# A change to a kernel

A Trainium2 kernel in Tile for eight cores. Each change is traced through the code before it is run; then its result is given, and at the end why.

## The inputs

From the reference program:

~~~python
D_MODEL = 2048
BATCH = 1
SEQ = 256
DEPTH = 2
HEAD_DIM = 64
N_Q_HEADS = 16
N_KV_HEADS = 4
Q_PER_KV = N_Q_HEADS // N_KV_HEADS
ATTN_WIDTH = N_Q_HEADS * HEAD_DIM
KV_WIDTH = N_KV_HEADS * HEAD_DIM
WINDOW = 128
BLOCK = 128
ROPE_THETA = 10000.0
SGU_GROUPS = 8
SGU_GROUP_DIM = 128
SGU_WIDTH = SGU_GROUPS * SGU_GROUP_DIM
CHUNK = 128
N_BRANCHES = 2
D_FF = ((-(-8 * D_MODEL // 3) + 255) // 256) * 256
IN_WIDTH = ATTN_WIDTH + 2 * KV_WIDTH + 2 * SGU_WIDTH + N_BRANCHES * D_MODEL
EPS = 1e-6
kernel_name = "hybrid_gated_swa_sgu_block"
_drawn_inputs = setup_float32
def setup_float32(seed: int = 0) -> dict:
    key = jax.random.key(0)
    ks = jax.random.split(key, 17)
    D = D_MODEL
    def nrm(k, shape, scale):
        return jax.random.normal(k, shape, jnp.float32) * scale
    return {
        "x": nrm(ks[0], (BATCH, SEQ, D), 1.0),
        "mix_norm": 1.0 + nrm(ks[1], (DEPTH, D), 0.02),
        "w_in": nrm(ks[2], (DEPTH, D, IN_WIDTH), D ** -0.5),
        "q_norm": 1.0 + nrm(ks[3], (DEPTH, HEAD_DIM), 0.02),
        "k_norm": 1.0 + nrm(ks[4], (DEPTH, HEAD_DIM), 0.02),
        "sinks": nrm(ks[5], (DEPTH, N_Q_HEADS), 0.5),
        "sgu_ln_g": 1.0 + nrm(ks[6], (DEPTH, SGU_WIDTH), 0.02),
        "sgu_ln_b": nrm(ks[7], (DEPTH, SGU_WIDTH), 0.02),
        "w_spatial": nrm(ks[8], (DEPTH, SGU_GROUPS, CHUNK, CHUNK), 0.5 * CHUNK ** -0.5),
        "b_spatial": 1.0 + nrm(ks[9], (DEPTH, SGU_GROUPS, CHUNK), 0.02),
        "w_attn_branch": nrm(ks[10], (DEPTH, ATTN_WIDTH, D), ATTN_WIDTH ** -0.5),
        "w_sgu_branch": nrm(ks[11], (DEPTH, SGU_WIDTH, D), SGU_WIDTH ** -0.5),
        "w_out": nrm(ks[12], (DEPTH, D, D), D ** -0.5),
        "ffn_norm": 1.0 + nrm(ks[13], (DEPTH, D), 0.02),
        "w_gate": nrm(ks[14], (DEPTH, D, D_FF), D ** -0.5),
        "w_up": nrm(ks[15], (DEPTH, D, D_FF), D ** -0.5),
        "w_down": nrm(ks[16], (DEPTH, D_FF, D), D_FF ** -0.5),
    }
def setup_float32(seed=0):
    import zlib
    import numpy as np
    out = dict(_drawn_inputs(seed))
    spreads = {}
    factors = {'mix_norm': 4.044,
     'q_norm': 8.0,
     'k_norm': 8.0,
     'sinks': 197.044,
     'sgu_ln_g': 24.456,
     'sgu_ln_b': 24.146,
     'b_spatial': 5.525,
     'ffn_norm': 10.292}
    for name, (base, spread) in spreads.items():
        noise = np.random.default_rng([zlib.crc32(name.encode()), seed]).standard_normal(out[name].shape)
        drawn = base * np.exp(spread * noise) if base else spread * noise
        out[name] = __import__('jax').numpy.asarray(drawn.astype(out[name].dtype))
    for name, factor in factors.items():
        out[name] = (out[name] * factor).astype(out[name].dtype)
    return out
def setup_inputs():
    return {k: jnp.asarray(v).astype(jnp.bfloat16) for k, v in setup_float32(0).items()}
~~~

## The kernel

This version passes the check below.

~~~python
import math
import re
import numpy as np
import ml_dtypes
import concourse.bass as bass
from concourse import mybir
A3 = ("core_a", "core_b", "hbm")
BF = mybir.dt.bfloat16
F32 = mybir.dt.float32
I32 = mybir.dt.int32
U16 = mybir.dt.uint16
ALU = mybir.AluOpType
AF = mybir.ActivationFunctionType
AX = mybir.AxisListType
EPS = 1e-6
ALL = [list(range(8))]
GELU_C = math.sqrt(0.044715)
GELU_K = math.sqrt(2.0 / math.pi)
FFCH = ((0, 384), (384, 320))
def input_shard_spec():
    return {
        "sgu_ln_g": (None, A3),
        "sgu_ln_b": (None, A3),
        "w_spatial": (None, A3, None, None),
        "b_spatial": (None, A3, None),
        "sinks": (None, A3),
        "ffn_norm": (None, A3),
        "w_attn_branch": (None, None, A3),
        "w_sgu_branch": (None, None, A3),
        "w_out": (None, None, A3),
        "w_gate": (None, None, A3),
        "w_up": (None, None, A3),
        "w_down": (None, A3, None),
    }
def _tables():
    pos = np.arange(256, dtype=np.float32)
    inv = np.power(np.float32(10000.0), -np.arange(0, 64, 2, dtype=np.float32) / np.float32(64)).astype(np.float32)
    ang = pos[:, None] * inv[None, :]
    c, s = np.cos(ang), np.sin(ang)
    cos = np.concatenate([c, c], axis=1).astype(np.float32)
    sin = np.concatenate([-s, s], axis=1).astype(np.float32)
    q = np.arange(128)[:, None]
    k = np.arange(128)[None, :]
    cur = np.where(k <= q, 0.0, -1e30)
    prev = np.where(k > q, 0.0, -1e30)
    rope = 8.0 * np.concatenate([cos.reshape(2, 128, 64), sin.reshape(2, 128, 64)], axis=2).astype(np.float32)
    rope = np.ascontiguousarray(rope.transpose(1, 0, 2)).reshape(128, 256).view(ml_dtypes.bfloat16)
    bf = ml_dtypes.bfloat16
    return np.concatenate([np.eye(128).astype(bf), rope, prev.astype(bf), cur.astype(bf)], axis=1)
def kernel(tc, ins, outs):
    nc = tc.nc
    out = outs[0]
    consts_d = nc.inline_tensor(_tables().view(np.uint16), name="c_tables")
    V, S, G, T = nc.vector, nc.scalar, nc.gpsimd, nc.tensor
    SYNC = mybir.DependencyInfo(mybir.DependencyClass.Sync, mybir.DependencyReason.DATA)
    with tc.sbuf_pool(name="wp", bufs=1) as wp, tc.sbuf_pool(name="cp", bufs=1) as cp, \
            tc.sbuf_pool(name="xp", bufs=1) as xp, tc.sbuf_pool(name="sp", bufs=1) as sp, \
            tc.sbuf_pool(name="s2", bufs=1) as sq2, \
            tc.psum_pool(name="pb", bufs=4) as pb, tc.psum_pool(name="pt", bufs=4) as pt:
        pid = nc.sync.partition_id()
        pidg = nc.gpsimd.partition_id()
        chain = []
        pace = [3.5]
        def wload(o, i):
            d = nc.sync.dma_start(out=o, in_=i)
            shape = i.shape
            us = 2.0 * float(np.prod(shape)) / 333e3 * (2 if shape[-1] < 256 else 1)
            ahead = 0.0
            for e, t in reversed(chain):
                ahead += t
                if ahead >= pace[0]:
                    tc.add_manual_dep(d.ins, e.ins.name, SYNC, reason="pace")
                    break
            chain.append((d, us))
            return d
        mhalf = cp.tile([128, 3], F32, name="mhalf")
        G.memset(mhalf[:], -0.5)
        consts = cp.tile([128, 896], U16, name="consts")
        S.dma_start(out=consts[:, 0:128], in_=consts_d[:, 0:128])
        g0r = cp.tile([16, 128], BF, name="g0r")
        S.dma_start(out=g0r[:], in_=ins["mix_norm"][0, :].rearrange("(t p) -> t p", p=128))
        gcr = cp.tile([6, 128], BF, name="gcr")
        xt = []
        for h in range(2):
            t = xp.tile([128, 2048], BF, name=f"xt{h}")
            wload(t[:], ins["x"][0, 128 * h:128 * h + 128, :])
            xt.append(t)
        ident = consts[:, 0:128].bitcast(BF)
        rope = consts[:, 128:640].bitcast(F32).rearrange("p (h c) -> p h c", h=2)
        mask_b = consts[:, 640:896].bitcast(BF)
        mask_a = consts[:, 768:896].bitcast(BF)
        def bload(src, shape, name, q=G):
            n = int(np.prod(shape))
            t = cp.tile([128, n], BF, name=name)
            q.dma_start(out=t[:], in_=src.partition_broadcast(128))
            if len(shape) == 1:
                return t
            return [t[:, i * shape[1]:(i + 1) * shape[1]] for i in range(shape[0])]
        qw = bload(ins["q_norm"][:, :].flatten(), (2, 64), "qw")
        kw = bload(ins["k_norm"][:, :].flatten(), (2, 64), "kw")
        lg, lb, snk = [], [], []
        w_sp = cp.tile([128, 2, 128], BF, name="w_sp")
        bs = cp.tile([128, 2], BF, name="bs")
        def load_tables():
            nc.sync.dma_start(out=consts[:, 128:640], in_=consts_d[:, 128:640])
        def load_small():
            snk.extend(bload(ins["sinks"][:, :].flatten(), (2, 2), "snk", nc.sync))
            nc.sync.dma_start(out=w_sp[:], in_=ins["w_spatial"][:, 0].rearrange("l i j -> i l j"))
            lg.extend(bload(ins["sgu_ln_g"][:, :].flatten(), (2, 128), "lg", nc.sync))
            lb.extend(bload(ins["sgu_ln_b"][:, :].flatten(), (2, 128), "lb", nc.sync))
            nc.sync.dma_start(out=gcr[0:4, :], in_=ins["ffn_norm"][:, :].rearrange("l (t p) -> (l t) p", p=128))
            nc.sync.dma_start(out=gcr[4:6, :], in_=ins["mix_norm"][1, bass.ds(pid * 256, 256)].rearrange("(t p) -> t p", p=128))
            nc.sync.dma_start(out=bs[:], in_=ins["b_spatial"][:, 0, :].rearrange("l i -> i l"))
        wd5 = wp.tile([128, 2048], BF, name="wd_5")
        V.memset(wd5[64:128, :], 0.0)
        hTt = [sp.tile([128, 6, 128], BF, name=f"hT{h}") for h in range(2)]
        for h in range(2):
            V.memset(hTt[h][64:128, 5, :], 0.0)
        wsT = []
        W = {}
        def load_mix(l):
            wi = ins["w_in"][l].rearrange("(t p) c -> p t c", p=128)
            w1 = [wp.tile([128, 8, 512], BF, name=f"w1_{kh}") for kh in range(2)]
            qkv = ((0, 128, pid * 128), (128, 64, (pid // 2) * 64 + 1024), (192, 64, (pid // 2) * 64 + 1280))
            uv = ((256, 128, pid * 128 + 1536), (384, 128, pid * 128 + 2560))
            for part in (qkv, uv):
                for q in range(4):
                    for c, n, src in part:
                        wload(w1[q // 2][:, 4 * (q % 2):4 * (q % 2) + 4, c:c + n], wi[:, 4 * q:4 * q + 4, bass.ds(src, n)])
                    if l == 0 and part is qkv and q == 0:
                        load_tables()
                    if l == 0 and part is uv and q == 0:
                        load_small()
                if l == 0 and part is qkv:
                    nc.sync.dma_start(out=consts[:, 640:896], in_=consts_d[:, 640:896])
            wg = []
            for kh in range(2):
                t = wp.tile([128, 8, 512], BF, name=f"wg_{kh}")
                for q in range(4):
                    kq, kd = slice(8 * kh + 2 * q, 8 * kh + 2 * q + 2), slice(2 * q, 2 * q + 2)
                    wload(t[:, kd, 0:256], wi[:, kq, bass.ds(pid * 256 + 3584, 256)])
                    wload(t[:, kd, 256:512], wi[:, kq, bass.ds(pid * 256 + 5632, 256)])
                wg.append(t)
            wa = wp.tile([128, 8, 256], BF, name="wa")
            for q in range(3):
                ks = slice(3 * q, min(3 * q + 3, 8))
                wload(wa[:, ks], ins["w_attn_branch"][l].rearrange("(t p) c -> p t c", p=128)[:, ks])
            ws = wp.tile([128, 8, 256], BF, name="ws")
            for q in range(3):
                ks = slice(3 * q, min(3 * q + 3, 8))
                wload(ws[:, ks], ins["w_sgu_branch"][l].rearrange("(t p) c -> p t c", p=128)[:, ks])
            wo = []
            wov = ins["w_out"][l].rearrange("(t p) c -> p t c", p=128)
            for kh in range(2):
                t = wp.tile([128, 8, 256], BF, name=f"wo_{kh}")
                for q in range(3):
                    k0, k1 = 3 * q, min(3 * q + 3, 8)
                    wload(t[:, k0:k1], wov[:, 8 * kh + k0:8 * kh + k1, :])
                wo.append(t)
            W[l] = dict(w1=w1, wg=wg, wa=wa, ws=ws, wo=wo)
        def load_gu(l):
            wgt, wup = [], []
            gv = ins["w_gate"][l].rearrange("(t p) c -> p t c", p=128)
            uv = ins["w_up"][l].rearrange("(t p) c -> p t c", p=128)
            for q in range(4):
                t = wp.tile([128, 4, 704], BF, name=f"wgt_{q}")
                u = wp.tile([128, 4, 704], BF, name=f"wup_{q}")
                for z in range(4):
                    wload(t[:, z], gv[:, 4 * q + z, :])
                    wload(u[:, z], uv[:, 4 * q + z, :])
                wgt.append(t)
                wup.append(u)
            W[l].update(wgt=wgt, wup=wup)
        def load_down(l):
            wd = [wp.tile([128, 2048], BF, name=f"wd_{q}") for q in range(5)] + [wd5]
            for z in range(2):
                for q in range(6):
                    n = 128 if q < 5 else 64
                    zs = slice(1024 * z, 1024 * z + 1024)
                    wload(wd[q][0:n, zs], ins["w_down"][l, 128 * q:128 * q + n, zs])
            W[l].update(wd=wd)
        def rms(ssq, tag):
            m = sp.tile([128, 1], F32, name="m_" + tag)
            G.tensor_scalar(m[:], ssq, 1.0 / 2048.0, EPS, ALU.mult, ALU.add)
            r = sp.tile([128, 1], F32, name="r_" + tag)
            G.tensor_tensor(r[:], m[:], mhalf[:, 0:1], ALU.pow)
            return m, r
        e1s = [xp.tile([128, 2, 128], BF, name=f"e1s{h}") for h in range(2)]
        e1d = [xp.tile([128, 8, 2, 128], BF, name=f"e1d{h}") for h in range(2)]
        e2s = [xp.tile([128, 2, 128], BF, name=f"e2s{h}") for h in range(2)]
        e2d = [xp.tile([128, 8, 2, 128], BF, name=f"e2d{h}") for h in range(2)]
        e3s = [xp.tile([128, 264], BF, name=f"e3s{h}") for h in range(2)]
        e3d = [xp.tile([128, 8, 264], BF, name=f"e3d{h}") for h in range(2)]
        e4s = xt
        e4d = e1d
        e5s = [xp.tile([128, 264], BF, name=f"e5s{h}") for h in range(2)]
        e5d = [xp.tile([128, 8, 264], BF, name=f"e5d{h}") for h in range(2)]
        shared = [t[:].bitcast(U16) if t.shape[-1] == 264 else t[:] for d in (e1d, e2d, e3d, e5d) for t in d]
        with tc.collective(replica_groups=ALL, shared_outs=shared, sems=28) as cc:
            sems = list(cc.sems)
            for h in range(2):
                G.memset(e3s[h][:], 0.0)
                G.memset(e5s[h][:], 0.0)
            g0p = pt.tile([128, 16], BF, name="ptr")
            T.transpose(g0p[:], g0r[:], ident[0:16, 0:16])
            g0 = cp.tile([128, 16], F32, name="g0")
            V.tensor_copy(g0[:], g0p[:])
            x_own = []
            mr0 = []
            load_mix(0)
            pace[0] = 2.2
            load_gu(0)
            load_down(0)
            ssq0 = []
            for h in range(2):
                sq = e2d[h][:].rearrange("p r a f -> p (r a f)")
                ssq = sp.tile([128, 1], F32, name=f"ssq0{h}")
                S.activation(sq, xt[h][:], AF.Square, accum_out=ssq[:])
                ssq0.append(ssq)
                t = xp.tile([128, 256], F32, name=f"xown{h}")
                G.tensor_copy(t[:], xt[h][:, bass.ds(pidg * 256, 256)])
                x_own.append(t)
            for h in range(2):
                for q in range(4):
                    p = pt.tile([128, 4, 128], BF, name="ptr")
                    for j in range(4):
                        k = 4 * q + j
                        T.transpose(p[:, j, :], xt[h][:, 128 * k:128 * k + 128], ident)
                    if h and q > 1:
                        for j in range(4):
                            S.activation(e5d[h][:, (4 * q + j) // 2, 128 * (j % 2):128 * (j % 2) + 128], p[:, j, :], AF.Copy,
                                         scale=g0[:, 4 * q + j:4 * q + j + 1])
                        continue
                    V.tensor_tensor(e5d[h][:, 2 * q:2 * q + 2, 0:256].rearrange("p a (b c) -> p a b c", b=2), p[:].rearrange("p (a b) c -> p a b c", a=2),
                                    g0[:, 4 * q:4 * q + 4].rearrange("p (a b) -> p a b", a=2).unsqueeze(3).broadcast_to([128, 2, 2, 128]), ALU.mult)
            nsnk, CT, ST, bsf = [], [], [], []
            gcol = cp.tile([128, 6], F32, name="gcol")
            tril = cp.tile([128, 128], BF, name="tril")
            bsft = cp.tile([128, 2], F32, name="bsft")
            def small_consts(l):
                if l == 0:
                    G.tensor_copy(bsft[:], bs[:])
                t = cp.tile([128, 2], F32, name=f"nsnk{l}")
                G.tensor_scalar(t[:], snk[l], -1.0, None, ALU.mult)
                nsnk.append(t)
                bsf.append(bsft[:, l:l + 1])
            def rope_tables(l):
                cl, sl = [], []
                for h in range(2):
                    ct = cp.tile([128, 3, 64], F32, name=f"ct{h}")
                    st = cp.tile([128, 3, 64], F32, name=f"st{h}")
                    for j0, n, w in ((0, 2, qw[l]), (2, 1, kw[l])):
                        bc = lambda a: a.unsqueeze(1).broadcast_to([128, n, a.shape[-1]])
                        G.tensor_tensor(ct[:, j0:j0 + n, :], bc(rope[:, h, 0:64]), bc(w), ALU.mult)
                        G.tensor_tensor(st[:, j0:j0 + n, 0:32], bc(rope[:, h, 64:96]), bc(w[:, 32:64]), ALU.mult)
                        G.tensor_tensor(st[:, j0:j0 + n, 32:64], bc(rope[:, h, 96:128]), bc(w[:, 0:32]), ALU.mult)
                    cl.append(ct)
                    sl.append(st)
                CT.append(cl)
                ST.append(sl)
            def spatial_mask(l):
                wm = sp.tile([128, 128], BF, name="wspm")
                if l == 0:
                    G.tensor_scalar(tril[:], mask_a, -1.0, None, ALU.is_ge)
                G.tensor_tensor(wm[:], w_sp[:, l, :], tril[:], ALU.mult)
                return wm
            def spatial(l, wm):
                p = pt.tile([128, 128], BF, name="ptr")
                T.transpose(p[:], wm[:], ident)
                t = cp.tile([128, 128], BF, name=f"wsT{l}")
                S.activation(t[:], p[:], AF.Copy)
                wsT.append(t)
            def exchange(dst, src, h, **kw):
                recv = sems.pop(0)
                inc = cc.remote_dma_broadcast_einops(dst, src, remote_sem=recv, **kw)
                cc.wait_inc(recv, inc, acquire=[dst])
            def norm_columns():
                p = pt.tile([128, 6], BF, name="ptr")
                T.transpose(p[:], gcr[:], ident[0:6, 0:6])
                V.tensor_copy(gcol[:], p[:])
            def x_ready(h, j0, es, ed, add):
                xg = sp.tile([128, 256], BF, name=f"xgn{h}")
                V.tensor_tensor(xg[:], x_own[h][:], add, ALU.add)
                sq = sp.tile([128, 256], BF, name="sqn")
                S.activation(sq[:], xg[:], AF.Square, accum_out=es[h][:, 256:258].bitcast(F32))
                V.tensor_tensor(x_own[h][:], x_own[h][:], add, ALU.add)
                yield
                p = pt.tile([128, 2, 128], BF, name="ptr")
                for j in range(2):
                    T.transpose(p[:, j, :], xg[:, 128 * j:128 * j + 128], ident)
                V.tensor_tensor(es[h][:, 0:256].rearrange("p (a b) -> p a b", a=2), p[:],
                                gcol[:, j0:j0 + 2].unsqueeze(2).broadcast_to([128, 2, 128]), ALU.mult)
                exchange(ed[h][:].bitcast(U16), es[h][:].bitcast(U16), h, repeat="R p f -> S p R f")
            def norm_stat(ed, h, tag):
                s = sp.tile([128, 1], F32, name="ss_" + tag)
                v = ed[h][:, :, 256:258].bitcast(F32).rearrange("p a b -> p (a b)")
                V.tensor_reduce(s[:], v, AX.X, ALU.add)
                return rms(s[:], tag)
            st = {}
            def xk(h, k):
                return e5d[h][:, k // 2, 128 * (k % 2):128 * (k % 2) + 128]
            def s1(l, h):
                w = W[l]["w1"]
                p = pb.tile([128, 256], F32, name="pbig")
                d = st[l, h] = dict(p=p)
                for k in range(16):
                    T.matmul(p[:], lhsT=xk(h, k), rhs=w[k // 8][:, k % 8, 0:256], start=k == 0, stop=k == 15)
                    if k % 4 == 3:
                        yield
                    if k == 7:
                        m, r = mr0[h] if l == 0 else norm_stat(e5d, h, f"a{h}")
                        d["r"] = r
                        sq = d["sq"] = sp.tile([128, 3, 65], F32, name=f"sqk{h}")
                        G.tensor_scalar(sq[:, :, 64], m[:].broadcast_to([128, 3]), 64.0 * EPS, None, ALU.mult)
                        d["rc"] = sp.tile([128, 1], F32, name=f"rc{h}")
                        G.tensor_scalar(d["rc"][:], r[:], GELU_C, None, ALU.mult)
                        d["hr"] = sp.tile([128, 1], F32, name=f"hr{h}")
                        G.tensor_scalar(d["hr"][:], r[:], 0.5, None, ALU.mult)
            def s1z(l, h):
                w = W[l]["w1"]
                p = pb.tile([128, 256], F32, name="pbig")
                st[l, h]["pz"] = p
                for k in range(16):
                    T.matmul(p[:], lhsT=xk(h, k), rhs=w[k // 8][:, k % 8, 256:512], start=k == 0, stop=k == 15)
                    if k % 4 == 3:
                        yield
            def sgu(l, h):
                d = st[l, h]
                p, r = d["pz"], d["r"]
                c2 = sp.tile([128, 256], F32, name=f"c2{h}")
                S.activation(c2[:], p[:], AF.Square, scale=d["rc"][:])
                z = sp.tile([128, 256], F32, name=f"z{h}")
                S.activation(z[:], p[:], AF.Copy, scale=r[:])
                yield
                V.scalar_tensor_tensor(c2[:], c2[:], 1.0, z[:], ALU.add, ALU.mult)
                S.activation(c2[:], c2[:], AF.Tanh, scale=GELU_K)
                yield
                gl = sp.tile([128, 256], F32, name=f"gl{h}")
                V.scalar_tensor_tensor(gl[:, 128:256], c2[:, 128:256], 1.0, z[:, 128:256], ALU.add, ALU.mult)
                bn = sp.tile([128, 6], F32, name=f"bn{h}")
                V.bn_stats(bn[:], gl[:, 128:256])
                mv = sp.tile([128, 2], F32, name=f"mv{h}")
                V.bn_aggr(mv[:], bn[:])
                lr = sp.tile([128, 1], F32, name=f"lr{h}")
                G.tensor_scalar(lr[:], mv[:, 1:2], 4.0 * EPS, None, ALU.add)
                G.tensor_tensor(lr[:], lr[:], mhalf[:, 0:1], ALU.pow)
                vc = gl[:, 128:256]
                V.scalar_tensor_tensor(vc, gl[:, 128:256], mv[:, 0:1], lg[l], ALU.subtract, ALU.mult)
                V.scalar_tensor_tensor(gl[:, 0:128], c2[:, 0:128], 1.0, z[:, 0:128], ALU.add, ALU.mult)
                yield
                vn = sp.tile([128, 128], BF, name=f"vn{h}")
                V.scalar_tensor_tensor(vn[:], vc, lr[:], lb[l], ALU.mult, ALU.add)
                sps = pt.tile([128, 128], F32, name="ptr")
                T.matmul(sps[:], lhsT=wsT[l][:], rhs=vn[:], start=True, stop=True)
                yield
                so = sp.tile([128, 128], BF, name=f"so{h}")
                V.scalar_tensor_tensor(so[:], sps[:], bsf[l], gl[:, 0:128], ALU.add, ALU.mult)
                tq = pt.tile([128, 128], BF, name="ptr")
                T.transpose(tq[:], so[:], ident)
                S.activation(e1s[h][:, 1, :], tq[:], AF.Copy, scale=0.5)
                exchange(e1d[h][:, :, 1, :], e1s[h][:, 1, :], h, repeat="R p f -> S p R f")
            def attn(l, h):
                d = st[l, h]
                p, r, sq = d["p"], d["r"], d["sq"]
                ct, sn = CT[l][h], ST[l][h]
                nb = 1 + h
                nk = 128 * nb
                S.activation(sq[:, :, 0:64], p[:, 0:192].rearrange("p (a b) -> p a b", a=3), AF.Square)
                ss = sp.tile([128, 3], F32, name=f"ssk{h}")
                V.tensor_reduce(ss[:], sq[:], AX.X, ALU.add)
                rs = sp.tile([128, 3], F32, name=f"rs{h}")
                G.tensor_tensor(rs[:, 2:3], ss[:, 2:3], mhalf[:, 0:1], ALU.pow)
                G.tensor_tensor(rs[:, 0:2], ss[:, 0:2], mhalf[:, 0:2], ALU.pow)
                rp = sp.tile([128, 2], F32, name=f"rp{h}")
                G.tensor_scalar(rp[:], rs[:, 0:2], 0.125, None, ALU.mult)
                rn = sp.tile([128, 2], F32, name=f"rn{h}")
                G.tensor_scalar(rn[:], rs[:, 0:2], -0.125, None, ALU.mult)
                pq = p[:, 0:192].rearrange("p (a b) -> p a b", a=3)
                qa = sp.tile([128, 3, 64], F32, name=f"qa{h}")
                V.tensor_tensor(qa[:], pq, ct[:], ALU.mult)
                qb = sp.tile([128, 3, 64], F32, name=f"qb{h}")
                V.tensor_tensor(qb[:, :, 0:32], pq[:, :, 32:64], sn[:, :, 0:32], ALU.mult)
                V.tensor_tensor(qb[:, :, 32:64], pq[:, :, 0:32], sn[:, :, 32:64], ALU.mult)
                yield
                V.tensor_tensor(qa[:, 2, :], qa[:, 2, :], qb[:, 2, :], ALU.add)
                qr = sp.tile([128, 3, 64], BF, name=f"qr{h}")
                V.tensor_tensor(qr[:, 0:2, :], qa[:, 0:2, :], qb[:, 0:2, :], ALU.add)
                yield
                S.activation(qr[:, 2, :], qa[:, 2, :], AF.Copy, scale=rs[:, 2:3])
                yield
                v = sp.tile([128, 64], BF, name=f"vt{h}")
                S.activation(v[:], p[:, 192:256], AF.Copy, scale=r[:])
                d["v"] = v
                yield
                tp = pt.tile([128, 3, 128], BF, name="ptr")
                for j in range(3):
                    T.transpose(tp[0:64, j, :], qr[:, j, :], ident)
                qk = sp.tile([64, 3, 128], BF, name=f"qkT{h}")
                V.tensor_copy(qk[:], tp[0:64])
                d["qk"] = qk
                sc = pt.tile([128, 2, nk], F32, name="ptr")
                T.matmul(sc[:], lhsT=ident, rhs=(mask_a, mask_b)[h].unsqueeze(1).broadcast_to([128, 2, nk]),
                         start=True, stop=False, skip_group_check=True)
                yield
                for hd in range(2):
                    for b in range(nb):
                        T.matmul(sc[:, hd, 128 * b:128 * b + 128], lhsT=qk[:, hd, :],
                                 rhs=st[l, h - nb + 1 + b]["qk"][:, 2, :],
                                 start=False, stop=True, skip_group_check=True)
                mx = sp.tile([128, 2], F32, name=f"mx{h}")
                V.tensor_reduce(mx[:], sc[:], AX.X, ALU.max)
                nm = sp.tile([128, 2], F32, name=f"nm{h}")
                V.tensor_tensor(nm[:], mx[:], rn[:], ALU.mult)
                yield
                V.tensor_tensor(nm[:], nm[:], nsnk[l][:], ALU.min)
                pr = sp.tile([128, 2, nk], BF, name=f"pr{h}")
                den = sp.tile([128, 2], F32, name=f"den{h}")
                es = sp.tile([128, 2], F32, name=f"es{h}")
                for hd in range(2):
                    S.activation(pr[:, hd, :], sc[:, hd, :], AF.Exp, bias=nm[:, hd:hd + 1], scale=rp[:, hd:hd + 1],
                                 accum_out=den[:, hd:hd + 1])
                V.tensor_tensor(es[:], nm[:], nsnk[l][:], ALU.subtract)
                S.activation(es[:], es[:], AF.Exp)
                yield
                V.tensor_tensor(den[:], den[:], es[:], ALU.add)
                V.reciprocal(den[:], den[:])
                for hd in range(2):
                    V.tensor_scalar(pr[:, hd, :], pr[:, hd, :], den[:, hd:hd + 1], None, ALU.mult)
                yield
                tp = pt.tile([128, 2, nk], BF, name="ptr")
                for hd in range(2):
                    for b in range(nb):
                        T.transpose(tp[:, hd, 128 * b:128 * b + 128], pr[:, hd, 128 * b:128 * b + 128], ident)
                pT = sp.tile([128, 2, nk], BF, name=f"pT{h}")
                V.tensor_copy(pT[:], tp[:])
                yield
                op = pt.tile([128, 128], F32, name="ptr")
                for hd in range(2):
                    for b in range(nb):
                        T.matmul(op[64 * hd:64 * hd + 64, :], lhsT=st[l, h - nb + 1 + b]["v"][:],
                                 rhs=pT[:, hd, 128 * b:128 * b + 128], start=b == 0, stop=b == nb - 1)
                V.tensor_copy(e1s[h][:, 0, :], op[:])
                exchange(e1d[h][:, :, 0, :], e1s[h][:, 0, :], h, repeat="R p f -> S p R f")
            def gates(l, h):
                w = W[l]["wg"]
                p = pb.tile([128, 512], F32, name="pbig")
                for k in range(16):
                    T.matmul(p[:], lhsT=xk(h, k), rhs=w[k // 8][:, k % 8, :], start=k == 0, stop=k == 15)
                    if k % 2 == 1 and k < 15:
                        yield
                t = sp.tile([128, 512], F32, name=f"tg{h}")
                S.activation(t[:], p[:], AF.Tanh, scale=st[l, h]["hr"][:])
                st[l, h]["tg"] = t
            def s2(l, h):
                w, tg = W[l], st[l, h]["tg"]
                mg = sp.tile([128, 2, 256], BF, name=f"mg{h}")
                for j in range(2):
                    p = pt.tile([128, 256], F32, name="ptr")
                    for k in range(8):
                        T.matmul(p[:], lhsT=e1d[h][:, k, j, :],
                                 rhs=w[("wa", "ws")[j]][:, k, :], start=k == 0, stop=k == 7)
                    if j == 0:
                        yield
                    V.scalar_tensor_tensor(mg[:, j, :], tg[:, 256 * j:256 * j + 256], 1.0, p[:], ALU.add, ALU.mult)
                yield
                tp = pt.tile([128, 2, 128], F32, name="ptr")
                for i in range(2):
                    for j in range(2):
                        T.matmul(tp[:, i, :], lhsT=mg[:, j, 128 * i:128 * i + 128], rhs=ident, start=j == 0, stop=j == 1)
                S.activation(e2s[h][:], tp[:], AF.Copy, scale=0.5)
                exchange(e2d[h][:], e2s[h][:], h, repeat="R p a f -> S p R a f")
            def s3(l, h):
                w = W[l]
                p = pt.tile([128, 256], F32, name="ptr")
                for k in range(16):
                    T.matmul(p[:], lhsT=e2d[h][:, k // 2, k % 2, :], rhs=w["wo"][k // 8][:, k % 8, :],
                             start=k == 0, stop=k == 15)
                yield
                yield from x_ready(h, 2 * l, e3s, e3d, p[:])
            def s4(l, h):
                w = W[l]
                t6 = hTt[h]
                hbs = []
                def flip(i):
                    c0, n = FFCH[i]
                    k0, nf = c0 // 128, n // 128
                    hb = hbs[i]
                    tp = pt.tile([128, 3, 128], BF, name="ptr")
                    for j in range(nf):
                        T.transpose(tp[:, j, :], hb[:, 128 * j:128 * j + 128], ident)
                    if n % 128:
                        T.transpose(tp[0:64, nf, :], hb[:, 128 * nf:128 * nf + 64], ident)
                    S.activation(t6[:, k0:k0 + nf, :], tp[:, 0:nf, :], AF.Copy)
                    if n % 128:
                        V.tensor_copy(t6[0:64, k0 + nf, :], tp[0:64, nf, :])
                outer = l == h == 0
                order = [(i, k, k + 2) for k in range(0, 12, 2) for i in range(2)] + [(i, k, k + 2) for i in range(2) for k in (12, 14)] if outer else [(0, 0, 16), (1, 0, 16)]
                ps = {}
                for i, k0, k1 in order:
                    c0, n = FFCH[i]
                    if i not in ps:
                        ps[i] = [pt.tile([128, n], F32, name="ptr") if (l, h, i) == (0, 1, 0) else pb.tile([128, n], F32, name="pbig")
                                 for _ in range(2)]
                    for k in range(k0, k1):
                        for p, nm in zip(ps[i], ("wgt", "wup")):
                            T.matmul(p[:], lhsT=e3d[h][:, k // 2, 128 * (k % 2):128 * (k % 2) + 128],
                                     rhs=w[nm][k // 4][:, k % 4, c0:c0 + n], start=k == 0, stop=k == 15)
                        if i == 0 and k == 7:
                            _, r = norm_stat(e3d, h, f"f{h}")
                            hr = sp.tile([128, 1], F32, name=f"fr{h}")
                            G.tensor_scalar(hr[:], r[:], 0.5, None, ALU.mult)
                            hr2 = sp.tile([128, 1], F32, name=f"fr2{h}")
                            G.tensor_tensor(hr2[:], hr[:], r[:], ALU.mult)
                        if i == 1 and k == (13 if outer else 11):
                            flip(0)
                        if k % 2 == 1 and k < 15:
                            yield
                    if k1 == 16:
                        t = sq2.tile([128, 384], F32, name="fft")[:, 0:n]
                        S.activation(t, ps[i][0][:], AF.Tanh, scale=hr[:])
                        V.scalar_tensor_tensor(t, t, 1.0, ps[i][0][:], ALU.add, ALU.mult)
                        hb = sq2.tile([128, n], BF, name=f"ffh{h}{c0}")
                        V.scalar_tensor_tensor(hb[:], t, hr2[:], ps[i][1][:], ALU.mult, ALU.mult)
                        hbs.append(hb)
                        yield
                flip(1)
            e4f = e4d[1][:].rearrange("p r a f -> p (r a f)")
            piece = {1: (0, 1024), 2: (1024, 1536), 3: (1536, 2048)}
            def slots(flat, c):
                a, b = piece[c]
                return flat[:, a:b].rearrange("p (s f) -> p s f", s=8)
            xres = e5d[1][:].rearrange("p r f -> p (r f)")[:, 0:2048]
            def residual():
                G.memset(xres, 0.0)
                G.tensor_copy(xres[:, bass.ds(pidg * 256, 256)], x_own[1][:])
            def s5(l, h):
                w, hT = W[l], hTt[h]
                last = l == 1 and h == 1
                ps = {}
                order = [(c, z) for c in range(4) for z in range(2)]
                if last or h == 0:
                    order = [(0, 0), (1, 0), (2, 0), (0, 1), (1, 1), (2, 1), (3, 0), (3, 1)]
                for c, half in order:
                    cs = slice(512 * c, 512 * c + 512)
                    if half == 0:
                        ps[c] = pb.tile([128, 512], F32, name="pbig")
                        if last:
                            T.matmul(ps[c][:], lhsT=ident, rhs=xres[:, cs], start=True, stop=False)
                    p = ps[c]
                    for k in range(3 * half, 3 * half + 3):
                        T.matmul(p[:], lhsT=hT[:, k, :], rhs=w["wd"][k][:, cs], start=k == 0 and not last, stop=k == 5)
                    if half:
                        o = e4s[h][:, cs]
                        if c % 2 or (l == 0 and h == 1 and c == 0):
                            S.activation(o, p[:], AF.Copy)
                        else:
                            V.tensor_copy(o, p[:])
                        if last and c:
                            exchange(slots(e4f, c), slots(e4s[h], c), h, rearrange="R p S c -> S p R c")
                    if (c, half) != (3, 1):
                        yield
                if not last:
                    exchange(e4d[h][:].rearrange("p r a f -> p r (a f)"), e4s[h][:].rearrange("p (s c) -> p s c", s=8), h,
                             rearrange="R p S c -> S p R c")
            def s6(l, h):
                o = e2s[h][:].rearrange("p a b -> p (a b)")
                g = e2d[h][:].rearrange("p r a f -> p r (a f)")
                od = out[0, 128 * h:128 * h + 128, :].rearrange("p (r f) -> p r f", r=8)
                def send(a, b):
                    exchange(g[:, :, a:b], o[:, a:b], h, repeat="R p f -> S p R f")
                    nc.sync.dma_start(out=od[:, :, a:b], in_=g[:, :, a:b])
                if l == 1 and h == 0:
                    p = sp.tile([128, 256], F32, name="c20")
                    V.tensor_reduce(p[:], e4d[h][:].rearrange("p r a f -> p (a f) r"), AX.X, ALU.add)
                    V.tensor_tensor(o, x_own[h][:], p[:], ALU.add)
                    send(0, 256)
                elif l == 1:
                    p = pt.tile([128, 256], F32, name="ptr")
                    for c in (1, 2, 3):
                        a, b = 64 * c if c > 1 else 0, 64 * c + 64
                        src = slots(e4f, c)
                        for k in range(8):
                            T.matmul(p[:, a:b], lhsT=ident, rhs=src[:, k], start=k == 0, stop=k == 7)
                        V.tensor_copy(o[:, a:b], p[:, a:b])
                        gf = e2d[h][:].rearrange("p r a f -> p (r a f)")
                        exchange(slots(gf, c), o[:, a:b], h, repeat="R p f -> S p R f")
                        a, b = piece[c]
                        nc.sync.dma_start(out=out[0, 128:256, a:b], in_=gf[:, a:b])
                        if c < 3:
                            yield
                else:
                    p = pt.tile([128, 256], F32, name="ptr")
                    for k in range(8):
                        T.matmul(p[:], lhsT=ident, rhs=e4d[h][:, k].rearrange("p a f -> p (a f)"), start=k == 0, stop=k == 7)
                    yield
                    yield from x_ready(h, 4, e5s, e5d, p[:])
                yield
            rope_tables(0)
            for h in range(2):
                mr0.append(rms(ssq0[h][:], f"x{h}"))
            kinds = dict(S1=s1, SZ=s1z, AT=attn, SG=sgu, G=gates, S2=s2, S3=s3, S4=s4, S5=s5, S6=s6)
            live = {}
            def warm(n):
                p = pt.tile([128, 512], F32, name="ptr")
                for _ in range(n):
                    T.matmul(p[:], lhsT=ident, rhs=xt[0][:, 0:512], start=True, stop=True)
            def go(plan):
                for tok in plan.split():
                    if tok[0] == "D":
                        warm(int(tok[1:]))
                        continue
                    kind, l, h, n = re.fullmatch(r"(S\d|SZ|AT|SG|G)([01])([AB])(\d*)", tok).groups()
                    key = kind, int(l), "AB".index(h)
                    if key not in live:
                        live[key] = kinds[kind](*key[1:])
                    for _ in range(int(n) if n else 99):
                        if next(live[key], "end") == "end":
                            break
            E = mybir.EngineType
            with tc.manual_schedule(engines={E.PE, E.DVE, E.Activation, E.Pool}):
                go("S10A1 S10B1 S10A1 S10B1 S10A1 S10B1 S10A AT0A2 S10B AT0B1 SZ0A1 SZ0B1 AT0A2 AT0B1 AT0A1")
                small_consts(0)
                go("AT0A1 AT0B2 AT0B1 SZ0A1 AT0A1 AT0B1")
                wm = spatial_mask(0)
                go("SZ0B1 AT0A1")
                spatial(0, wm)
                go("AT0B1 SZ0A1 AT0A1 SZ0B1 AT0A AT0B1 SZ0A SG0A1 SZ0B SG0A1 D2 AT0B1 SG0B1 SG0A1 D2 AT0B G0A3 SG0B1 SG0A1 G0A2 SG0A SG0B1 G0A2"
                   " SG0B1 G0A S20A1 SG0B G0B1 S20A1 G0B2 S20A")
                norm_columns()
                go("G0B S20B1 S30A2 S30A S20B1 S20B S40A4 S30B2 S40A2 S30B S40A4")
                rope_tables(1)
                small_consts(1)
                go("S40A2 S40B3 S40A2 S40B3")
                pace[0] = 2.4
                load_mix(1)
                go("S40A2 S50A1 S40B1 S40A S50A S40B5 S60A2 S40B1 S60A")
                wm = spatial_mask(1)
                go("S40B3 S50B1 S11A S40B AT1A2")
                pace[0] = 2.0
                load_gu(1)
                spatial(1, wm)
                go("SZ1A AT1A2 SG1A1 AT1A1 SG1A1 S50B1 AT1A1 G1A2 AT1A1 SG1A1 S50B1 G1A1 AT1A1 S50B1 SG1A1 AT1A1 G1A2 SG1A AT1A S50B2 G1A S21A2 S50B1 S21A S50B")
                pace[0] = 1.9
                load_down(1)
                go("S31A2 S60B1 S31A S60B1 S60B S41A1 S11B2 S41A1 S11B AT1B2 SZ1B AT1B3 S41A1 SG1B1 AT1B1 S41A1 SG1B1 S41A1 AT1B1 SG1B1 S41A1 AT1B1 G1B4 SG1B1 AT1B1 G1B1"
                   " SG1B S41A1 AT1B G1B S41A1 S21B2 S41A1 S21B S41A7 S31B2 S51A2 S31B S41A S51A")
                residual()
                go("S41B10 S61A S41B6 S51B2 S41B S51B S61B2 D3 S61B")
~~~

## The check

Each version is built for the chip and then run in the instruction-level simulator with its race detector on. The run must end, and the outputs must be finite and agree with the reference within bounds. A version can fail by a data race, a semaphore race, a deadlock, NaN or inf, wrong values, a read of memory that it has not written, or a refusal by the build. The simulator fills memory that was never written with NaN and refuses most reads of bytes that still belong to an earlier tile. Tile gives a tile its slot at its first write; tiles of one tag take their slots in the order in which the code first writes them, while other ready work may be reordered; a deadlock over slots is found when the kernel is built.

## Change 1, to the kernel above

~~~diff
--- before.py
+++ after.py
@@ -1,7 +1,6 @@
 import math
 import re
 import numpy as np
-import ml_dtypes
 import concourse.bass as bass
 from concourse import mybir
 A3 = ("core_a", "core_b", "hbm")
@@ -39,18 +38,12 @@
     c, s = np.cos(ang), np.sin(ang)
     cos = np.concatenate([c, c], axis=1).astype(np.float32)
     sin = np.concatenate([-s, s], axis=1).astype(np.float32)
-    q = np.arange(128)[:, None]
-    k = np.arange(128)[None, :]
-    cur = np.where(k <= q, 0.0, -1e30)
-    prev = np.where(k > q, 0.0, -1e30)
     rope = 8.0 * np.concatenate([cos.reshape(2, 128, 64), sin.reshape(2, 128, 64)], axis=2).astype(np.float32)
-    rope = np.ascontiguousarray(rope.transpose(1, 0, 2)).reshape(128, 256).view(ml_dtypes.bfloat16)
-    bf = ml_dtypes.bfloat16
-    return np.concatenate([np.eye(128).astype(bf), rope, prev.astype(bf), cur.astype(bf)], axis=1)
+    return np.ascontiguousarray(rope.transpose(1, 0, 2)).reshape(128, 256)
 def kernel(tc, ins, outs):
     nc = tc.nc
     out = outs[0]
-    consts_d = nc.inline_tensor(_tables().view(np.uint16), name="c_tables")
+    consts_d = nc.inline_tensor(_tables(), name="c_tables")
     V, S, G, T = nc.vector, nc.scalar, nc.gpsimd, nc.tensor
     SYNC = mybir.DependencyInfo(mybir.DependencyClass.Sync, mybir.DependencyReason.DATA)
     with tc.sbuf_pool(name="wp", bufs=1) as wp, tc.sbuf_pool(name="cp", bufs=1) as cp, \
@@ -75,42 +68,38 @@
             return d
         mhalf = cp.tile([128, 3], F32, name="mhalf")
         G.memset(mhalf[:], -0.5)
-        consts = cp.tile([128, 896], U16, name="consts")
-        S.dma_start(out=consts[:, 0:128], in_=consts_d[:, 0:128])
         g0r = cp.tile([16, 128], BF, name="g0r")
         S.dma_start(out=g0r[:], in_=ins["mix_norm"][0, :].rearrange("(t p) -> t p", p=128))
-        gcr = cp.tile([6, 128], BF, name="gcr")
+        row = cp.tile([1, 772], BF, name="row")
+        c0 = 0
+        for nm in ("q_norm", "k_norm", "sgu_ln_g", "sgu_ln_b", "sinks"):
+            n = int(np.prod(ins[nm].shape))
+            S.dma_start(out=row[:, c0:c0 + n], in_=ins[nm][:, :].flatten().unsqueeze(0))
+            c0 += n
+        gcr = cp.tile([8, 128], BF, name="gcr")
+        ropet = cp.tile([128, 256], F32, name="ropet")
+        rope = ropet[:].rearrange("p (h c) -> p h c", h=2)
+        ident_t = cp.tile([128, 128], BF, name="ident")
+        ident = ident_t[:]
+        G.memset(ident, 1.0)
+        G.affine_select(out=ident, in_=ident, pattern=[[-1, 128]], compare_op=ALU.is_equal, fill=0.0, base=0, channel_multiplier=1)
+        ones = cp.tile([1, 128], BF, name="ones")
+        V.memset(ones[:], 1.0)
+        masks = cp.tile([128, 256], BF, name="masks")
+        mask_b = masks[:]
+        mask_a = masks[:, 128:256]
         xt = []
         for h in range(2):
             t = xp.tile([128, 2048], BF, name=f"xt{h}")
             wload(t[:], ins["x"][0, 128 * h:128 * h + 128, :])
             xt.append(t)
-        ident = consts[:, 0:128].bitcast(BF)
-        rope = consts[:, 128:640].bitcast(F32).rearrange("p (h c) -> p h c", h=2)
-        mask_b = consts[:, 640:896].bitcast(BF)
-        mask_a = consts[:, 768:896].bitcast(BF)
-        def bload(src, shape, name, q=G):
-            n = int(np.prod(shape))
-            t = cp.tile([128, n], BF, name=name)
-            q.dma_start(out=t[:], in_=src.partition_broadcast(128))
-            if len(shape) == 1:
-                return t
-            return [t[:, i * shape[1]:(i + 1) * shape[1]] for i in range(shape[0])]
-        qw = bload(ins["q_norm"][:, :].flatten(), (2, 64), "qw")
-        kw = bload(ins["k_norm"][:, :].flatten(), (2, 64), "kw")
-        lg, lb, snk = [], [], []
         w_sp = cp.tile([128, 2, 128], BF, name="w_sp")
-        bs = cp.tile([128, 2], BF, name="bs")
-        def load_tables():
-            nc.sync.dma_start(out=consts[:, 128:640], in_=consts_d[:, 128:640])
+        def load_wsp(l):
+            nc.sync.dma_start(out=w_sp[:, l, :], in_=ins["w_spatial"][l, 0])
         def load_small():
-            snk.extend(bload(ins["sinks"][:, :].flatten(), (2, 2), "snk", nc.sync))
-            nc.sync.dma_start(out=w_sp[:], in_=ins["w_spatial"][:, 0].rearrange("l i j -> i l j"))
-            lg.extend(bload(ins["sgu_ln_g"][:, :].flatten(), (2, 128), "lg", nc.sync))
-            lb.extend(bload(ins["sgu_ln_b"][:, :].flatten(), (2, 128), "lb", nc.sync))
             nc.sync.dma_start(out=gcr[0:4, :], in_=ins["ffn_norm"][:, :].rearrange("l (t p) -> (l t) p", p=128))
             nc.sync.dma_start(out=gcr[4:6, :], in_=ins["mix_norm"][1, bass.ds(pid * 256, 256)].rearrange("(t p) -> t p", p=128))
-            nc.sync.dma_start(out=bs[:], in_=ins["b_spatial"][:, 0, :].rearrange("l i -> i l"))
+            nc.sync.dma_start(out=gcr[6:8, :], in_=ins["b_spatial"][:, 0, :])
         wd5 = wp.tile([128, 2048], BF, name="wd_5")
         V.memset(wd5[64:128, :], 0.0)
         hTt = [sp.tile([128, 6, 128], BF, name=f"hT{h}") for h in range(2)]
@@ -128,11 +117,11 @@
                     for c, n, src in part:
                         wload(w1[q // 2][:, 4 * (q % 2):4 * (q % 2) + 4, c:c + n], wi[:, 4 * q:4 * q + 4, bass.ds(src, n)])
                     if l == 0 and part is qkv and q == 0:
-                        load_tables()
-                    if l == 0 and part is uv and q == 0:
+                        nc.sync.dma_start(out=ropet[:], in_=consts_d[:, :])
+                    if l == 0 and part is qkv and q == 2:
                         load_small()
-                if l == 0 and part is qkv:
-                    nc.sync.dma_start(out=consts[:, 640:896], in_=consts_d[:, 640:896])
+                if part is uv:
+                    load_wsp(l)
             wg = []
             for kh in range(2):
                 t = wp.tile([128, 8, 512], BF, name=f"wg_{kh}")
@@ -205,11 +194,24 @@
             T.transpose(g0p[:], g0r[:], ident[0:16, 0:16])
             g0 = cp.tile([128, 16], F32, name="g0")
             V.tensor_copy(g0[:], g0p[:])
+            rows = cp.tile([128, 772], BF, name="rows")
+            for a, b in ((0, 256), (256, 772)):
+                for c in range(a, b, 512):
+                    e = min(c + 512, b)
+                    p = pt.tile([128, 512], F32, name="ptr")
+                    T.matmul(p[:, 0:e - c], lhsT=ones[:], rhs=row[:, c:e], start=True, stop=True)
+                    if a:
+                        S.activation(rows[:, c:e], p[:, 0:e - c], AF.Copy)
+                    else:
+                        V.tensor_copy(rows[:, c:e], p[:, 0:e - c])
+            qw, kw, lg, lb = ([rows[:, o + i * n:o + i * n + n] for i in range(2)] for o, n in ((0, 64), (128, 64), (256, 128), (512, 128)))
+            snk = [rows[:, 768:770], rows[:, 770:772]]
             x_own = []
             mr0 = []
             load_mix(0)
             pace[0] = 2.2
             load_gu(0)
+            pace[0] = 2.6
             load_down(0)
             ssq0 = []
             for h in range(2):
@@ -234,16 +236,13 @@
                     V.tensor_tensor(e5d[h][:, 2 * q:2 * q + 2, 0:256].rearrange("p a (b c) -> p a b c", b=2), p[:].rearrange("p (a b) c -> p a b c", a=2),
                                     g0[:, 4 * q:4 * q + 4].rearrange("p (a b) -> p a b", a=2).unsqueeze(3).broadcast_to([128, 2, 2, 128]), ALU.mult)
             nsnk, CT, ST, bsf = [], [], [], []
-            gcol = cp.tile([128, 6], F32, name="gcol")
+            gcol = cp.tile([128, 8], F32, name="gcol")
             tril = cp.tile([128, 128], BF, name="tril")
-            bsft = cp.tile([128, 2], F32, name="bsft")
             def small_consts(l):
-                if l == 0:
-                    G.tensor_copy(bsft[:], bs[:])
                 t = cp.tile([128, 2], F32, name=f"nsnk{l}")
                 G.tensor_scalar(t[:], snk[l], -1.0, None, ALU.mult)
                 nsnk.append(t)
-                bsf.append(bsft[:, l:l + 1])
+                bsf.append(gcol[:, 6 + l:7 + l])
             def rope_tables(l):
                 cl, sl = [], []
                 for h in range(2):
@@ -260,8 +259,6 @@
                 ST.append(sl)
             def spatial_mask(l):
                 wm = sp.tile([128, 128], BF, name="wspm")
-                if l == 0:
-                    G.tensor_scalar(tril[:], mask_a, -1.0, None, ALU.is_ge)
                 G.tensor_tensor(wm[:], w_sp[:, l, :], tril[:], ALU.mult)
                 return wm
             def spatial(l, wm):
@@ -275,8 +272,8 @@
                 inc = cc.remote_dma_broadcast_einops(dst, src, remote_sem=recv, **kw)
                 cc.wait_inc(recv, inc, acquire=[dst])
             def norm_columns():
-                p = pt.tile([128, 6], BF, name="ptr")
-                T.transpose(p[:], gcr[:], ident[0:6, 0:6])
+                p = pt.tile([128, 8], BF, name="ptr")
+                T.transpose(p[:], gcr[:], ident[0:8, 0:8])
                 V.tensor_copy(gcol[:], p[:])
             def x_ready(h, j0, es, ed, add):
                 xg = sp.tile([128, 256], BF, name=f"xgn{h}")
@@ -598,6 +595,12 @@
             rope_tables(0)
             for h in range(2):
                 mr0.append(rms(ssq0[h][:], f"x{h}"))
+            G.memset(mask_b, 0.0)
+            G.affine_select(out=masks[:, 0:128], in_=masks[:, 0:128], pattern=[[1, 128]], compare_op=ALU.is_gt, fill=-1e30,
+                            base=0, channel_multiplier=-1)
+            G.affine_select(out=mask_a, in_=mask_a, pattern=[[-1, 128]], compare_op=ALU.is_ge, fill=-1e30,
+                            base=0, channel_multiplier=1)
+            G.tensor_scalar(tril[:], mask_a, -1.0, None, ALU.is_ge)
             kinds = dict(S1=s1, SZ=s1z, AT=attn, SG=sgu, G=gates, S2=s2, S3=s3, S4=s4, S5=s5, S6=s6)
             live = {}
             def warm(n):
@@ -624,9 +627,9 @@
                 wm = spatial_mask(0)
                 go("SZ0B1 AT0A1")
                 spatial(0, wm)
+                norm_columns()
                 go("AT0B1 SZ0A1 AT0A1 SZ0B1 AT0A AT0B1 SZ0A SG0A1 SZ0B SG0A1 D2 AT0B1 SG0B1 SG0A1 D2 AT0B G0A3 SG0B1 SG0A1 G0A2 SG0A SG0B1 G0A2"
                    " SG0B1 G0A S20A1 SG0B G0B1 S20A1 G0B2 S20A")
-                norm_columns()
                 go("G0B S20B1 S30A2 S30A S20B1 S20B S40A4 S30B2 S40A2 S30B S40A4")
                 rope_tables(1)
                 small_consts(1)
@@ -634,12 +637,14 @@
                 pace[0] = 2.4
                 load_mix(1)
                 go("S40A2 S50A1 S40B1 S40A S50A S40B5 S60A2 S40B1 S60A")
-                wm = spatial_mask(1)
                 go("S40B3 S50B1 S11A S40B AT1A2")
                 pace[0] = 2.0
                 load_gu(1)
+                go("SZ1A AT1A2 SG1A1 AT1A1 SG1A1 S50B1")
+                wm = spatial_mask(1)
+                go("AT1A1")
                 spatial(1, wm)
-                go("SZ1A AT1A2 SG1A1 AT1A1 SG1A1 S50B1 AT1A1 G1A2 AT1A1 SG1A1 S50B1 G1A1 AT1A1 S50B1 SG1A1 AT1A1 G1A2 SG1A AT1A S50B2 G1A S21A2 S50B1 S21A S50B")
+                go("G1A2 AT1A1 SG1A1 S50B1 G1A1 AT1A1 S50B1 SG1A1 AT1A1 G1A2 SG1A AT1A S50B2 G1A S21A2 S50B1 S21A S50B")
                 pace[0] = 1.9
                 load_down(1)
                 go("S31A2 S60B1 S31A S60B1 S60B S41A1 S11B2 S41A1 S11B AT1B2 SZ1B AT1B3 S41A1 SG1B1 AT1B1 S41A1 SG1B1 S41A1 AT1B1 SG1B1 S41A1 AT1B1 G1B4 SG1B1 AT1B1 G1B1"
~~~

### Trace

1. Inventory, in diff order.
 - `_tables` returns only the fp32 rope table, [128, 256]; `ml_dtypes` goes.
 - The `consts` tile goes. `row` [1, 772], `gcr` [8, 128], `ropet`, `ident_t`, `ones` and `masks` come, with `G.affine_select` building identity and masks.
 - `bload`, `load_tables`, `bs` go; `load_wsp(l)` loads one layer of `w_sp`; `load_small` writes `gcr` rows 0 to 7.
 - `load_mix`: `ropet` after qkv q=0, `load_small` after qkv q=2, `load_wsp(l)` after uv.
 - `rows` [128, 772] is made by three matmuls through tag `ptr`; `qw, kw, lg, lb, snk` become its slices.
 - `load_down(0)` gets pace 2.6. `gcol` has 8 columns; `bsf` points into it.
 - `tril` and the masks are made before the manual schedule; `norm_columns` moves earlier; `spatial_mask(1)` and `spatial(1)` move later.

2. Rope table. The array is fp32, transposed to [128, 2, 128] and reshaped to [128, 256]. The view `"p (h c) -> p h c"` with h=2 gives cos in columns 0:64 and sin in 64:128 of each half. `rope_tables` reads 0:64, 64:96 and 96:128, so the layout matches the earlier bitcast. No remaining line names `ml_dtypes`, `consts`, `bs` or `bload`.

3. Is the identity right? The tile is 1.0, and the expression is 0 + p - j. Under `is_equal` the element stays where p = j and becomes 0.0 elsewhere. For p=0, only j=0 keeps 1; for p=127, only j=127. The Pool write precedes every transpose in the code, and Tile orders the accesses. The operand is in SBUF, which Pool may use.

4. The masks. `mask_b` is zeroed over 256 columns. The first half keeps zero where j - p > 0, otherwise -1e30: the previous block's k > q. The second keeps zero where p - j >= 0: k <= q. Head 0 uses `mask_a` (columns 128:256), head 1 all 256. `tril` is `mask_a >= -1`, so 1 on and below the diagonal. All is written before `go`, and `small_consts` does not touch it. Consecutive Pool operations overlap in place, but Tile tracks the tile.

5. `row` offsets. The per-core shapes are (2,64), (2,64), (2,128), (2,128), (2,2): the removed `bload` calls used exactly these. The ends are 128, 256, 512, 768, 772. Every byte is written by an ACT-queue DMA before the matmuls. The loop: (0,256) gives c=0, e=256; (256,772) gives c=256, e=768 and c=768, e=772. Widths are 256, 512 and 4; 512 fp32 is one 2 KiB bank, the limit the Trainium skill's PSUM page gives for a matmul output. K=1 multiplies bf16 by 1.0 with `start=True`, so the fp32 result is exact, and the copy back to bf16 is exact too. Only the written columns of `p` are read.

6. The slices: `qw[i]` at 64i, `kw[i]` at 128+64i, `lg[i]` at 256+128i, `lb[i]` at 512+128i, `snk` at 768:770 and 770:772. They agree with the offsets above. The generator unpacks into four lists, bound before `small_consts`, `rope_tables` or `sgu` runs. Dtype stays bf16, as with the removed tiles.

7. `gcol` columns 6 and 7. Is `bsf` read before it is written? `small_consts(0)` only takes an address. `norm_columns()` now stands before the plan string holding the first `SG0A1`, and the read is after SG's third yield, so the DVE write comes first in the code. `gcr` rows 0:4, 4:6, 6:8 are all loaded; the transpose uses `ident[0:8, 0:8]` and a bf16 [128, 8] output, an even count. The column of layer l is row 6+l, `b_spatial[l, 0]`: the same values as the removed `bs`. Moving `load_small` to qkv q=2 only makes it earlier.

8. `ptr` slots at the moved `norm_columns`. By then AT0A has run 2+2+1+1+1+1 = 8 steps, so its `sc` has been read by Exp in step 7. AT0B has run 1+1+2+1+1 = 6, so its `sc` is live. `spatial(0)` and `norm_columns` take two more tiles, each read by an ACT or DVE instruction issued right behind. At most three of four slots are needed before `AT0B1` frees `sc`. No cycle.

9. `spatial(1)`. AT1A has run 2+2+1+1 = 6 steps: its `sc` is the only held `ptr` tile, and S50B uses `pbig`. `wsT[1]` is appended after two SG1A steps, while the fourth reads it. `wspm` has one slot, whose earlier tile was read by `spatial(0)`'s transpose long before. Does Pool wait on something behind itself? `load_wsp(1)` follows the `w1` loads, which need only S1 and SZ of layer 0, already issued; SZ1A needs those loads anyway. It closes.

10. SBUF must be added up, with 32-byte padding per partition. wp: 24576 + 16384 + 16384 + 8192 + 8192 + 45056 = 118784. xp: 8192 + 1024 + 8192 + 1024 + 8192 + 1088 + 8448 + 1088 + 8448 + 2048 = 47744. sp, with c2/z/gl at 6144, tg 4096, hT 3072 and the rest, comes to 30016. s2: 1536 + 2816 = 4352.

11. cp now: 32 + 256 + 1568 + 256 + 1024 + 256 + 256 + 512 + 512 + 64 + 1568 + 32 + 256 + 64 + 3072 + 512 = 10240, against 8480 before. The total is 211136 bytes. The Trainium skill's SBUF page gives 224 - 16, about 208 KiB usable. That leaves about 1,700 bytes: tight, but it fits on the printed tiles. Any further reservation by the builder is not printed.

12. Semaphores and pacing. `exchange` calls are unchanged, so the 28 semaphores serve as before. The pace change only selects an earlier load to wait on; an edge always points backwards in `chain`. `load_wsp` stays outside `chain`. The two layers of `w_sp` are disjoint bytes, each loaded before its own `spatial_mask`.

13. Weighing. No race, stale read or wrong index was found. The remaining risks are the SBUF margin of step 11, and a builder limit on `affine_select` that the Trainium skill does not state. The riskiest new access is `bsf` through `gcol[:, 6 + l:7 + l]`, closed by `norm_columns()` placed after `spatial(0, wm)` and before the SG tokens. The forecast is a pass.

Verdict before the run: it passes the check (chance of passing: 84 in 100).

### Result

The version passed the check.

## Why change 1 passed

A near version read memory that it had not written, or went out of bounds:

~~~text
concourse.bass_interp.WorkerFailure: Worker process crashed during simulation: 1 (exit code 1), 2 (exit code 1), 3 (exit code 1), 4 (exit code 1), 5 (exit code 1), 6 (exit code 1), 7 (exit code 1), 8 (exit code 1)
Worker 1 raised RuntimeError: Attempt to read data for sbuf tensor masks_136 (id: 13) accessed memory that's uninitialized
(The other workers' errors are in this exception's `raised`, and on stderr.)
~~~

From that version to this one:

~~~diff
--- before.py
+++ after.py
@@ -240,11 +240,4 @@
             tril = cp.tile([128, 128], BF, name="tril")
             def small_consts(l):
-                if l == 0:
-                    G.memset(mask_b, 0.0)
-                    G.affine_select(out=masks[:, 0:128], in_=masks[:, 0:128], pattern=[[1, 128]], compare_op=ALU.is_gt, fill=-1e30,
-                                    base=0, channel_multiplier=-1)
-                    G.affine_select(out=mask_a, in_=mask_a, pattern=[[-1, 128]], compare_op=ALU.is_ge, fill=-1e30,
-                                    base=0, channel_multiplier=1)
-                    G.tensor_scalar(tril[:], mask_a, -1.0, None, ALU.is_ge)
                 t = cp.tile([128, 2], F32, name=f"nsnk{l}")
                 G.tensor_scalar(t[:], snk[l], -1.0, None, ALU.mult)
@@ -603,4 +596,10 @@
             for h in range(2):
                 mr0.append(rms(ssq0[h][:], f"x{h}"))
+            G.memset(mask_b, 0.0)
+            G.affine_select(out=masks[:, 0:128], in_=masks[:, 0:128], pattern=[[1, 128]], compare_op=ALU.is_gt, fill=-1e30,
+                            base=0, channel_multiplier=-1)
+            G.affine_select(out=mask_a, in_=mask_a, pattern=[[-1, 128]], compare_op=ALU.is_ge, fill=-1e30,
+                            base=0, channel_multiplier=1)
+            G.tensor_scalar(tril[:], mask_a, -1.0, None, ALU.is_ge)
             kinds = dict(S1=s1, SZ=s1z, AT=attn, SG=sgu, G=gates, S2=s2, S3=s3, S4=s4, S5=s5, S6=s6)
             live = {}
~~~

The place that could most easily have broken is the first read of `masks`. In `attn`, the fifth segment ends with `T.matmul(sc[:], lhsT=ident, rhs=(mask_a, mask_b)[h]...`. The first plan string runs `AT0A2`, `AT0A2` and `AT0A1`, which is 2+2+1 = 5 segments, so row block A reads `mask_a` before `small_consts(0)` is called. AT0B has then run only two segments.

The version keeps this right by placing `G.memset(mask_b, 0.0)` and both `affine_select` calls before the first `go`. All 256 columns are then written ahead of the read in code order, and Tile derives the dependency from that order.

The near version had the same lines inside `small_consts` under `if l == 0`, after that plan string. The tracer met the read with no earlier writer to depend on. The message, "sbuf tensor masks_136 ... uninitialized", names the tile but not the instruction; this matmul is the only reader of `masks` that the code issues before `small_consts(0)`, and every later reader follows the writes, so it is the one. In the kernel before the change, `consts[:, 640:896]` was filled by a DMA in `load_mix(0)`, also called before the first `go`.

The rule comes from the message (this matmul's read of unwritten SBUF is refused) together with the code's order.

The trace in hindsight. Step 4 decided it: "All is written before `go`". It did not count the five AT0A segments that make this placement necessary, and step 13 ranked `bsf` as the riskiest access instead. Step 4 is false in "Head 0 uses `mask_a`": `h` there is the block of 128 rows, and both heads of block A use `mask_a` while both heads of block B use all 256 columns; the order of the writes is not affected. Step 7 is imprecise in "after SG's third yield": `so` reads `bsf[l]` after the fourth yield, which follows the `sps` matmul; the conclusion stands. The space sums of steps 10 and 11 recount to 211136 bytes, about 1,700 below the limit of about 212,800, and the segment counts of steps 8 and 9 hold. The pass settles, for the build and simulator, the doubts about a further SBUF reservation and about `affine_select`, which rested on unprinted limits. It settles nothing about the chip.

To carry over. When a constant's load is replaced by on-chip building under a hand-written plan, count the generator segments run before the building lines and confirm that none of them already reads the tile.
